# A change to a kernel

A Trainium2 kernel in Tile for eight cores. Each change is traced through the code before it is run; then its result is given, and at the end why.

## The inputs

From the reference program:

~~~python
D_MODEL = 1024
BATCH = 1
SEQ = 512
DEPTH = 1
GRID_W = 64
CTX_LEN = 256
N_MIXERS = 2
RMS_EPS = 1e-6
HG_HEADS = 8
HG_KDIM = D_MODEL // HG_HEADS
HG_VDIM = D_MODEL // HG_HEADS
HG_CHUNK = 64
N_HG = (DEPTH + N_MIXERS - 1) // N_MIXERS
S5_GROUP = 16
S5_GROUPS = D_MODEL // S5_GROUP
S5_STATE = 64
S5_EIG_MAX = -1e-4
S5_DT_MIN = 1e-3
S5_DT_MAX = 1e-1
N_S5 = DEPTH // N_MIXERS
N_EXPERTS = 32
TOP_K = 4
D_FF = D_MODEL
SWIGLU_ALPHA = 1.702
SWIGLU_LIMIT = 7.0
MOE_BLOCK = 128
kernel_name = "hybrid_hgrn2_s5_moe_prefix_dit"
F32 = jnp.float32
_drawn_inputs = setup_float32
def setup_float32(seed: int = 0) -> dict:
    key = jax.random.key(0)
    keys = iter(jax.random.split(key, 40))
    def normal(shape, scale):
        return jax.random.normal(next(keys), shape, F32) * scale
    def gain(shape):
        return 1.0 + normal(shape, 0.02)
    d, g, p, gc = D_MODEL, S5_GROUPS, S5_STATE, S5_GROUP
    n_idx = jnp.arange(p, dtype=F32)
    return {
        "x": normal((BATCH, SEQ, d), 1.0),
        "c": normal((BATCH, d), 1.0),
        "ctx": normal((BATCH, CTX_LEN, d), 1.0),
        "c_ctx": normal((d,), 1.0),
        "mod_w": normal((DEPTH, d, 6 * d), d ** -0.5),
        "mod_b": normal((DEPTH, 6 * d), 0.02),
        "norm1_g": gain((DEPTH, d)),
        "norm2_g": gain((DEPTH, d)),
        "hg_w_in": normal((N_HG, d, 5 * d), d ** -0.5),
        "hg_lb_logits": normal((N_HG + 1, 2, d), 0.1),
        "hg_norm_g": gain((N_HG, d)),
        "hg_w_out": normal((N_HG, d, d), d ** -0.5),
        "s5_a_re": -0.5 + normal((N_S5, 2, g, p), 0.01),
        "s5_a_im": math.pi * n_idx + normal((N_S5, 2, g, p), 0.01),
        "s5_log_dt": jax.random.uniform(next(keys), (N_S5, 2, g), F32, math.log(S5_DT_MIN), math.log(S5_DT_MAX)),
        "s5_b_re": normal((N_S5, g, p, gc), (2 * gc) ** -0.5),
        "s5_b_im": normal((N_S5, g, p, gc), (2 * gc) ** -0.5),
        "s5_c_re": normal((N_S5, 2, g, gc, p), p ** -0.5),
        "s5_c_im": normal((N_S5, 2, g, gc, p), p ** -0.5),
        "s5_d": normal((N_S5, d), 1.0),
        "s5_w_glu": normal((N_S5, d, 2 * d), d ** -0.5),
        "s5_b_glu": normal((N_S5, 2 * d), 0.02),
        "router_w": normal((DEPTH, d, N_EXPERTS), d ** -0.5),
        "router_b": normal((DEPTH, N_EXPERTS), 0.01),
        "moe_w1": normal((DEPTH, N_EXPERTS, d, 2 * D_FF), d ** -0.5),
        "moe_b1": normal((DEPTH, N_EXPERTS, 2 * D_FF), 0.02),
        "moe_w2": normal((DEPTH, N_EXPERTS, D_FF, d), D_FF ** -0.5),
        "moe_b2": normal((DEPTH, N_EXPERTS, d), 0.02),
        "final_g": gain((d,)),
    }
def setup_float32(seed=0):
    import zlib
    import numpy as np
    out = dict(_drawn_inputs(seed))
    spreads = {}
    factors = {'ctx': 3.467,
     'hg_lb_logits': 5.943,
     'router_b': 2.955,
     'moe_b1': 6.654,
     'moe_b2': 8.0,
     'final_g': 2.726}
    for name, (base, spread) in spreads.items():
        noise = np.random.default_rng([zlib.crc32(name.encode()), seed]).standard_normal(out[name].shape)
        drawn = base * np.exp(spread * noise) if base else spread * noise
        out[name] = jnp.asarray(drawn.astype(out[name].dtype))
    for name, factor in factors.items():
        out[name] = (out[name] * factor).astype(out[name].dtype)
    return out
def setup_inputs():
    return {k: jnp.asarray(v).astype(jnp.bfloat16) for k, v in setup_float32(0).items()}
~~~

## The kernel

This version passes the check below. Parts that the changes do not touch are left out, as marked.

~~~python
from concourse import mybir
import concourse.bass as bass
BF = mybir.dt.bfloat16
F32 = mybir.dt.float32
I32 = mybir.dt.int32
ALU = mybir.AluOpType
ACT = mybir.ActivationFunctionType
AX = mybir.AxisListType
ET = mybir.EngineType
G8 = [list(range(8))]
EPS = 1e-6
def input_shard_spec():
    ab = ("core_a", "core_b")
    abh = ("core_a", "core_b", "hbm")
    return {
        "mod_w": (None, None, abh),
        "mod_b": (None, abh),
        "moe_w1": (None, ab, None, None),
        "moe_b1": (None, ab, None),
        "moe_w2": (None, ab, "hbm", None),
    }
def kernel(tc, ins, outs):
    nc = tc.nc
    V, S, P, T = nc.vector, nc.scalar, nc.gpsimd, nc.tensor
    pid = nc.partition_id()
    half = pid % 2
    ftab = nc.dram_tensor("ftab", [512, 1024], BF, kind="Internal")
    ytab = nc.dram_tensor("ytab", [640, 1024], BF, kind="Internal")
    def coll(dst, src, **kw):
        with tc.collective(replica_groups=G8, shared_outs=[dst], sems=1) as cc:
            inc = cc.remote_dma_broadcast_einops(dst, src, remote_sem=cc.sems[0], **kw)
            cc.wait_inc(cc.sems[0], inc, acquire=[dst])
    def bc(ap, shape):
        return ap.to_broadcast(shape)
    with tc.sbuf_pool(name="const", bufs=1) as cp, \
# ... lines 36 to 38 left out
        def ps(dt=F32):
            return pp.tile([128, 512 if dt == F32 else 1024], dt, name="ps", tag="ps")
        W1, W2 = {}, {}
        def alloc_expert(e, pool):
            W1[e] = pool.tile([128, 8, 2, 512], BF, name=f"w1_{e}", tag="w1")
            W2[e] = pool.tile([128, 4, 1024], BF, name=f"w2_{e}", tag="w2")
        def load_pieces(e, i0=0, i1=12):
            src = ins["moe_w1"][0, e].rearrange("(k p) (g c) -> p k g c", p=128, g=2)
            src2 = ins["moe_w2"][0, e].rearrange("(k p) n -> p k n", p=128)
            for i in range(i0, i1):
                if i < 8:
                    k, g = (i % 4) * 2, i // 4
                    nc.sync.dma_start(out=W1[e][:, k:k + 2, g, :],
                                      in_=src[:, k:k + 2, g, bass.ds(half * 512, 512)])
                else:
                    nc.sync.dma_start(out=W2[e][:, i - 8, :], in_=src2[:, i - 8, :])
        def load_expert(e, pool):
            alloc_expert(e, pool)
            load_pieces(e)
        ones_m = cp.tile([128, 128], BF, name="ones_m")
        V.memset(ones_m[:], 1.0)
        epsc = cp.tile([128, 1], F32, name="epsc")
        V.memset(epsc[:], EPS)
        ident = cp.tile([128, 128], BF, name="ident")
        P.affine_select(out=ident[:], in_=ones_m[:], pattern=[[-1, 128]], compare_op=ALU.is_equal,
                        fill=0.0, base=0, channel_multiplier=1)
        identf = cp.tile([128, 128], F32, name="identf")
        P.tensor_copy(identf[:], ident[:])
        vecb = cp.tile([128, 21], F32, name="vecb")
        n1g, n2g, hng = vecb[:, 0:8], vecb[:, 8:16], vecb[:, 16:17]
        mods = cp.tile([128, 8, 12], F32, name="mods")
        modv = mods[:].rearrange("p r (j a) -> p (r j) a", a=2)
        sh1, sc1, g1 = modv[:, 0:8], modv[:, 8:16], modv[:, 16:24, 0]
        sh2, sc2, g2 = modv[:, 24:32, 0], modv[:, 32:40, 0], modv[:, 40:48, 0]
        b2 = cp.tile([32, 1024], BF, name="b2")
        b1t = cp.tile([128, 2, 512], BF, name="b1t")
        fgr = cp.tile([128, 512], BF, name="fgr")
        tri = cp.tile([128, 128], BF, name="tri")
        iod = cp.tile([128, 256], BF, name="iod")
        sel16 = cp.tile([128, 16], BF, name="sel16")
        sele = cp.tile([128, 8, 128], BF, name="sele")
        rc = cp.tile([128, 4, 8, 5], BF, name="rc")
        basep = cp.tile([128, 1], F32, name="basep")
        negm = cp.tile([128, 1], F32, name="negm")
        pairm = cp.tile([128, 2, 64], F32, name="pairm")
        selt = cp.tile([128, 4, 64], BF, name="selt")
        htok = cp.tile([128, 512], F32, name="htok")
        g2r = cp.tile([128, 512], F32, name="g2r")
        wT = cp.tile([32, 64], BF, name="wT")
        wd = cp.tile([64, 4, 2, 8], F32, name="wd")
        wo = cp.tile([128, 4, 8], F32, name="wo")
        def col(ap, n):
            return ap.to_broadcast([128, n])
        with tc.sbuf_pool(name="front", bufs=1) as fp:
            r8 = lambda ap: ap.rearrange("(k p) -> k p", p=128)
            zt = fp.tile([128, 1024], BF, name="zt")
            V.memset(zt[:], 0.0)
            V.memset(b1t[:], 0.0)
            stga = fp.tile([22, 128], BF, name="stga")
            stgb = fp.tile([21, 128], BF, name="stgb")
            nc.scalar.dma_start(out=stga[0:8, :], in_=r8(ins["c"][0]))
            nc.scalar.dma_start(out=stga[8:16, :], in_=r8(ins["c_ctx"][:]))
            nc.scalar.dma_start(out=stga[16:22, :], in_=r8(ins["mod_b"][0]))
            modw = fp.tile([128, 8, 768], BF, name="modw", tag="modw")
            mws = ins["mod_w"][0].rearrange("(k p) n -> p k n", p=128)
            for j in range(0, 768, 256):
                nc.sync.dma_start(out=modw[:, :, j:j + 256], in_=mws[:, :, j:j + 256])
            xr = fp.tile([128, 6, 1024], BF, name="xr", tag="xr")
# ... lines 107 to 117 left out
            at = [fp.tile([128, 12], F32, name=f"at{d}") for d in range(2)]
            smask = [fp.tile([128, 12, 64], BF, name=f"smask{d}") for d in range(2)]
# ... lines 120 to 133 left out
            S.preload_act_table_set("natural_log_exp_and_others")
            def sigmoid(dst, zc, tmp):
                S.activation(tmp, zc, ACT.Exp, scale=-1.0)
                S.activation(tmp, tmp, ACT.Ln, bias=1.0)
                S.activation(dst, tmp, ACT.Exp, scale=-1.0)
            vps = ps(BF)
            T.transpose(vps[:, 0:22], stga[:], ident[0:22, 0:22])
            veca = fp.tile([128, 22], F32, name="veca")
            V.tensor_copy(veca[:], vps[:, 0:22])
            cc_ = fp.tile([128, 16], F32, name="cc_")
            V.tensor_scalar(out=cc_[:], in0=veca[:, 0:16], scalar1=-80.0, scalar2=None, op0=ALU.max)
            sg_c = fp.tile([128, 16], F32, name="sg_c")
            sigmoid(sg_c[:], cc_[:], cc_[:])
            sc_b = fp.tile([128, 4, 8], BF, name="sc_b")
            scf = sc_b[:].rearrange("p a k -> p (a k)")
            V.tensor_tensor(out=sg_c[:], in0=sg_c[:], in1=veca[:, 0:16], op=ALU.mult)
            V.tensor_copy(scf[:, 0:16], sg_c[:])
            V.tensor_tensor(out=scf[:, 16:32], in0=sg_c[:], in1=scf[:, 0:16], op=ALU.subtract)
            mps = ps()
            for j in range(6):
                for k in range(8):
                    T.matmul(mps[:, j * 4:j * 4 + 4], lhsT=modw[:, k, j * 128:(j + 1) * 128], rhs=sc_b[:, :, k],
                             start=(k == 0), stop=(k == 7))
            mod_mine = fp.tile([128, 6, 2], F32, name="mod_mine")
# ... lines 158 to 161 left out
            win = fp.tile([128, 8, 5, 128], BF, name="win")
# ... lines 163 to 167 left out
            xo = fp.tile([64, 1024], BF, name="xo")
            nc.sync.dma_start(out=xo[:], in_=ins["x"][0, bass.ds(pid * 64, 64), :])
            wout = fp.tile([128, 8, 1024], BF, name="wout")
# ... lines 171 to 173 left out
            rwb = fp.tile([128, 8, 32], BF, name="rwb")
            nc.sync.dma_start(out=rwb[:], in_=ins["router_w"][0].rearrange("(k p) e -> p k e", p=128))
            rbb = fp.tile([64, 32], BF, name="rbb")
# ... lines 177 to 189 left out
            ssq = fp.tile([128, 6], F32, name="ssq")
            rst = fp.tile([128, 6], F32, name="rst")
            xpl = [ps(BF) for _ in range(4)]
            xpc = [ps(BF) for _ in range(2)]
            for t in range(6):
# ... lines 195 to 198 left out
                if t in (1, 3):
                    junkv = fp.tile([128, 1024], BF, name="junkv")
                    V.scalar_tensor_tensor(out=junkv[:], in0=xr[:, t, :], scalar=1.0, in1=xr[:, t, :], op0=ALU.mult,
                                           op1=ALU.mult, accum_out=ssq[:, t:t + 1])
                else:
                    junk = fp.tile([128, 1024], BF, name="junk", tag="sqx")
                    S.activation(junk[:], xr[:, t, :], ACT.Square, accum_out=ssq[:, t:t + 1])
            Rb = fp.tile([128, 768], F32, name="Rb")
            Rps = [ps(), ps()]
            for i, (t0, t1) in enumerate(((0, 4), (4, 6))):
                S.activation(rst[:, t0:t1], ssq[:, t0:t1], ACT.Ln, scale=1.0 / 1024, bias=epsc[:])
                S.activation(rst[:, t0:t1], rst[:, t0:t1], ACT.Exp, scale=-0.5)
                for t in range(t0, t1):
                    T.matmul(Rps[i][:, (t - t0) * 128:(t - t0 + 1) * 128], lhsT=col(rst[:, t:t + 1], 128), rhs=identf[:],
                             start=True, stop=True)
                S.activation(Rb[:, t0 * 128:t1 * 128], Rps[i][:, 0:(t1 - t0) * 128], ACT.Copy)
            vpb = ps(BF)
            T.transpose(vpb[:, 0:21], stgb[:], ident[0:21, 0:21])
            V.tensor_copy(vecb[:], vpb[:, 0:21])
            lb0, lb1 = vecb[:, 17:19], vecb[:, 19:21]
            lbm = fp.tile([128, 2], F32, name="lbm")
            V.tensor_tensor(out=lbm[:], in0=lb0, in1=lb1, op=ALU.max)
            lbe = fp.tile([128, 2, 2], F32, name="lbe")
            V.tensor_tensor(out=lbe[:], in0=vecb[:, 17:21].rearrange("p (l d) -> p l d", d=2),
                            in1=bc(lbm[:].rearrange("p (o d) -> p o d", o=1), [128, 2, 2]), op=ALU.subtract)
            S.activation(lbe[:], lbe[:], ACT.Exp)
            lbs = fp.tile([128, 2], F32, name="lbs")
            V.tensor_tensor(out=lbs[:], in0=lbe[:, 0], in1=lbe[:, 1], op=ALU.add)
            V.reciprocal(lbs[:], lbs[:])
            omb = fp.tile([128, 2], F32, name="omb")
            V.tensor_tensor(out=omb[:], in0=lbe[:, 1], in1=lbs[:], op=ALU.mult)
            lb = fp.tile([128, 2], F32, name="lb")
            V.tensor_tensor(out=lb[:], in0=lbe[:, 0], in1=lbs[:], op=ALU.mult)
            nomb = fp.tile([128, 2], F32, name="nomb")
            V.tensor_scalar(out=nomb[:], in0=omb[:], scalar1=-1.0, scalar2=None, op0=ALU.mult)
            s1 = fp.tile([128, 8, 2], F32, name="s1")
            V.scalar_tensor_tensor(out=s1[:], in0=sc1, scalar=1.0,
                                   in1=bc(n1g.rearrange("p (k o) -> p k o", o=1), [128, 8, 2]),
                                   op0=ALU.add, op1=ALU.mult)
            shb = fp.tile([128, 8, 2, 2], BF, name="shb")
            V.tensor_copy(shb[:, :, 0, :], sh1)
            V.tensor_tensor(out=shb[:, :, 1, :], in0=sh1, in1=shb[:, :, 0, :], op=ALU.subtract)
            s2 = fp.tile([128, 8], F32, name="s2")
            xT = fp.tile([128, 8, 768], BF, name="xT")
            tmpc = fp.tile([128, 8, 256], F32, name="tmpc", tag="modw")
            for k in range(8):
                V.scalar_tensor_tensor(out=xT[:, k, 0:512], in0=xpl[k // 2][:, (k % 2) * 512:(k % 2) * 512 + 512],
                                       scalar=s1[:, k, 0:1], in1=Rb[:, 0:512], op0=ALU.mult, op1=ALU.mult)
                S.activation(tmpc[:, k, :], xpc[k // 4][:, (k % 4) * 256:(k % 4) * 256 + 256], ACT.Copy,
                             scale=s1[:, k, 1:2])
                P.tensor_tensor(out=xT[:, k, 512:768], in0=tmpc[:, k, :], in1=Rb[:, 512:768], op=ALU.mult)
            V.scalar_tensor_tensor(out=s2[:], in0=sc2, scalar=1.0, in1=n2g, op0=ALU.add, op1=ALU.mult)
            bia = fp.tile([128, 5, 2], F32, name="bia")
            def bias_of(g0, g1_):
                bps = ps()
                for g in range(g0, g1_):
                    for k in range(8):
                        T.matmul(bps[:, (g - g0) * 4:(g - g0) * 4 + 4], lhsT=win[:, k, g, :],
                                 rhs=shb[:, k].rearrange("p a b -> p (a b)"), start=(k == 0), stop=(k == 7))
                bpv = bps[:, 0:(g1_ - g0) * 4].rearrange("p (g a b) -> p g a b", a=2, b=2)
                V.tensor_copy(bia[:, g0:g1_], bpv[:, :, 0])
                V.tensor_tensor(out=bia[:, g0:g1_], in0=bia[:, g0:g1_], in1=bpv[:, :, 1], op=ALU.add)
            def proj(g, lo, hi):
                p = ps()
                for k in range(8):
                    T.matmul(p[:, 0:hi - lo], lhsT=win[:, k, g, :], rhs=xT[:, k, lo:hi], start=(k == 0), stop=(k == 7))
                return p
            def clampz(dst, p, g, a, n):
                V.tensor_scalar(out=dst, in0=p[:, 0:n], scalar1=bia[:, g, a:a + 1], scalar2=-80.0, op0=ALU.add, op1=ALU.max)
            zc = [fp.tile([128, 768], F32, name=f"zc{d}") for d in range(2)]
            zq = fp.tile([128, 512], F32, name="zq", tag="zq")
            zg = fp.tile([128, 512], F32, name="zg", tag="zt")
            sgm = [fp.tile([128, 768], F32, name=f"sgm{d}") for d in range(2)]
            lf = zc
            kk = [fp.tile([128, 768], BF, name=f"kk{d}") for d in range(2)]
            qp = [fp.tile([128, 512], BF, name=f"qp{d}") for d in range(2)]
            kp = [fp.tile([128, 768], BF, name=f"kp{d}") for d in range(2)]
            kpT = [fp.tile([128, 6, 128], BF, name=f"kpT{d}") for d in range(2)]
            Aall = [fp.tile([128, 12], F32, name=f"A{d}") for d in range(2)]
            ee = [fp.tile([128, 768], BF, name=f"ee{d}") for d in range(2)]
            eq = [fp.tile([128, 512], BF, name=f"eq{d}") for d in range(2)]
            orders = [[8, 9, 10, 11] + list(range(8)), [11, 10, 9, 8] + list(range(7, -1, -1))]
            bdl = fp.tile([128, 4, 768], F32, name="bdl", tag="xr")
            ref, lst = (31, 32), (63, 0)
            def gate_act(d):
                sigmoid(sgm[d][:], zc[d][:], zc[d][:])
                S.activation(lf[d][:], sgm[d][:], ACT.Ln, scale=omb[:, d:d + 1], bias=lb[:, d:d + 1])
                P.tensor_scalar(out=kk[d][:], in0=sgm[d][:], scalar1=nomb[:, d:d + 1], scalar2=omb[:, d:d + 1],
                                op0=ALU.mult, op1=ALU.add)
            def bview(d):
                return bdl[:, d * 2, :].rearrange("p (c t) -> p c t", t=64)
            def dview(d):
                return bdl[:, d * 2 + 1, :].rearrange("p (c t) -> p c t", t=64)
            def scan(d):
                bf_, sm = bdl[:, d * 2, :], smask[d][:].rearrange("p c t -> p (c t)")
                if d == 0:
                    V.tensor_tensor_scan(bf_, sm, lf[d][:], 0.0, ALU.mult, ALU.add)
                else:
                    V.tensor_tensor_scan(bf_[:, ::-1], sm[:, ::-1], lf[d][:, ::-1], 0.0, ALU.mult, ALU.add)
            def delta(d):
                V.tensor_tensor(out=dview(d), in0=bview(d), in1=bc(bview(d)[:, :, ref[d]:ref[d] + 1], [128, 12, 64]),
                                op=ALU.subtract)
                S.activation(ee[d][:], bdl[:, d * 2 + 1, :], ACT.Exp, scale=-1.0)
                S.activation(eq[d][:], bdl[:, d * 2 + 1, 0:512], ACT.Exp)
            def chunk_decay(d):
                def setA(dst, src, n):
                    V.tensor_tensor(out=at[d][:, dst:dst + n], in0=bview(d)[:, dst:dst + n, ref[d]],
                                    in1=dview(d)[:, src:src + n, lst[d]], op=ALU.add)
                if d == 0:
                    setA(9, 8, 3)
                    setA(0, 11, 1)
                    setA(1, 0, 7)
                else:
                    setA(8, 9, 3)
                    setA(7, 8, 1)
                    setA(0, 1, 7)
                S.activation(Aall[d][:], at[d][:], ACT.Exp)
            def kprime(d):
                V.tensor_tensor(out=kp[d][:], in0=kk[d][:], in1=ee[d][:], op=ALU.mult)
                tp = ps(BF)
                for t in range(6):
                    T.transpose(tp[:, t * 128:(t + 1) * 128], kp[d][:, t * 128:(t + 1) * 128], ident[:])
                S.activation(kpT[d][:].rearrange("p t c -> p (t c)"), tp[:, 0:768], ACT.Copy)
# ... lines 322 to 337 left out
            def silu(dst, z, nm, tag):
                e_ = fp.tile([128, 512], F32, name=nm, tag=tag)
                S.activation(e_[:], z, ACT.Exp, scale=-1.0)
                P.tensor_scalar(out=e_[:], in0=e_[:], scalar1=1.0, scalar2=1.0, op0=ALU.add, op1=ALU.mult)
                def fin_():
                    V.reciprocal(e_[:], e_[:])
                    V.tensor_tensor(out=dst, in0=z, in1=e_[:], op=ALU.mult)
                return fin_
            qs = fp.tile([128, 512], BF, name="qs")
            q_div = silu(qs[:], zq[:], "eq_", "sqx")
            vv = fp.tile([128, 6, 128], BF, name="vv")
# ... lines 349 to 359 left out
            vb = fp.tile([128, 2, 128], F32, name="vb")
# ... lines 361 to 371 left out
            ucx = [ps(), ps()]
            ul = [[ps(), ps()], None]
            def Uap(d, c):
                hh = c % 2
                if c >= 8:
                    i = d * 2 + (c - 8) // 2
                    return ucx[hh][:, i * 128:(i + 1) * 128]
                return ul[d][hh][:, (c // 2) * 128:(c // 2 + 1) * 128]
            def Umm(d):
                for c in orders[d][:-1]:
                    sl = slice((c % 2) * 64, (c % 2) * 64 + 64)
                    T.matmul(Uap(d, c), lhsT=kpT[d][sl, c // 2, :], rhs=vv[sl, c // 2, :], start=True, stop=True)
            X = [[fp.tile([128, 128], F32, name=f"X{d}{i}") for i in range(2)] for d in range(2)]
            Tst = [fp.tile([128, 8, 128], BF, name=f"T{d}", tag=("win", "xT")[d]) for d in range(2)]
            scs = fp.tile([128, 2, 4, 64], BF, name="scs")
            def step(d, i):
                c = orders[d][i]
                A = Aall[d][:, c:c + 1]
                Xi, Xo = X[d][i % 2], X[d][(i + 1) % 2]
                if c < 8:
                    if d == 0 or i % 2 == 0:
                        S.activation(Tst[d][:, c, :], Xi[:], ACT.Copy, scale=A)
                    else:
                        P.tensor_scalar(out=Tst[d][:, c, :], in0=Xi[:], scalar1=A, scalar2=None, op0=ALU.mult)
                if i == 0:
                    V.tensor_copy(Xo[:], Uap(d, c))
                elif i < 11:
                    V.scalar_tensor_tensor(out=Xo[:], in0=Xi[:], scalar=A, in1=Uap(d, c), op0=ALU.mult, op1=ALU.add)
# ... lines 400 to 405 left out
            gs = fp.tile([128, 512], F32, name="gs", tag="sgm0")
            g_div = silu(gs[:], zg[:], "eg_", "junkv")
            cmask = fp.tile([128, 2, 4, 64], BF, name="cmask")
# ... lines 409 to 415 left out
            sel = fp.tile([128, 8, 16], BF, name="sel")
# ... lines 417 to 423 left out
            for i in range(2):
                P.tensor_tensor(out=pairm[:, i, :], in0=identf[:, 0:64], in1=identf[:, 64:128], op=ALU.add)
            rwf = fp.tile([128, 8, 32], F32, name="rwf")
            P.tensor_copy(rwf[:], rwb[:])
# ... lines 428 to 447 left out
            op_ = [ps(), ps()]
            first = [True, True]
            for c in range(8):
                hh = c % 2
# ... lines 452 to 462 left out
            o_sb = fp.tile([128, 4, 2, 64], F32, name="o_sb", tag="zq")
            osq = fp.tile([128, 4, 2, 64], BF, name="osq", tag="osq")
# ... lines 465 to 472 left out
            lno = fp.tile([128, 512], F32, name="lno", tag="sqx")
            S.activation(lno[:], msp[:], ACT.Ln, scale=1.0 / 128, bias=epsc[:])
            S.activation(lno[:], lno[:], ACT.Exp, scale=-0.5)
            og = fp.tile([128, 512], BF, name="og", tag="osq")
            V.tensor_tensor(out=og[:], in0=o_sb[:].rearrange("p c h t -> p (c h t)"), in1=lno[:], op=ALU.mult)
            V.tensor_reduce(out=sel16[:], in_=sel[:].rearrange("p r u -> p u r"), axis=AX.X, op=ALU.max)
            P.memset(selt[:], 0.0)
            for t in range(4):
                P.tensor_copy(selt[:, t, :].rearrange("p (u t) -> p t u", t=4)[:, t, :], sel16[:])
            oa = fp.tile([128, 8, 64], BF, name="oa")
            coll(oa[:], og[:], rearrange="R p (S s) -> S p R s")
            hT = fp.tile([128, 8, 64], F32, name="hT", tag="xr")
            xt = ps(BF)
            for k in range(8):
                T.transpose(xt[:, k * 64:(k + 1) * 64], xo[:, k * 128:(k + 1) * 128], ident[0:64, 0:64])
            V.tensor_copy(hT[:].rearrange("p k s -> p (k s)"), xt[:, 0:512])
            s2r = fp.tile([128, 512], F32, name="s2r", tag="Rb")
            sh2r = fp.tile([128, 512], F32, name="sh2r", tag="modw")
            for src, dst in ((s2[:], s2r), (sh2, sh2r), (g2, g2r)):
                rp = ps()
                for k in range(8):
                    T.matmul(rp[(k // 4) * 64:(k // 4) * 64 + 64, (k % 4) * 128:(k % 4) * 128 + 128],
                             lhsT=col(src[:, k:k + 1], 64), rhs=identf[:], start=True, stop=True)
                S.activation(dst[:], rp[:], ACT.Copy)
            rb2 = fp.tile([64, 32], F32, name="rb2")
            rp = ps()
            for k in range(8):
                T.matmul(rp[0:64, 0:32], lhsT=col(sh2[:, k:k + 1], 64), rhs=rwf[:, k, :], start=(k == 0), stop=(k == 7))
            V.tensor_tensor(out=rb2[:], in0=rp[0:64, 0:32], in1=rbb[:], op=ALU.add)
# ... lines 502 to 504 left out
            for m in range(8):
                for h in range(8):
                    T.matmul(yp[:, m * 64:(m + 1) * 64], lhsT=wout[:, h, m * 128:(m + 1) * 128], rhs=oa[:, h, :],
                             start=(h == 0), stop=(h == 7))
            k1b = lambda ap: bc(ap.rearrange("p (k o) -> p k o", o=1), [128, 8, 64])
            yt = fp.tile([128, 8, 64], F32, name="yt", tag="zc0")
            V.tensor_tensor(out=yt[:], in0=yp[:].rearrange("p (k s) -> p k s", s=64), in1=k1b(g1), op=ALU.mult)
            V.tensor_tensor(out=hT[:], in0=hT[:], in1=yt[:], op=ALU.add)
            hsq_ = fp.tile([128, 8, 64], BF, name="hsq_", tag="sgm1")
            S.activation(hsq_[:], hT[:], ACT.Square)
            hs2 = fp.tile([128, 8, 64], F32, name="hs2", tag="zc1")
            V.tensor_tensor(out=hs2[:], in0=hT[:], in1=k1b(s2[:]), op=ALU.mult)
            rsp = ps()
            for i in range(2):
# ... lines 519 to 528 left out
            r2 = fp.tile([128, 1], F32, name="r2")
            S.activation(r2[:], rsp[:, 0:1], ACT.Ln, scale=1.0 / 1024, bias=epsc[:])
            S.activation(r2[:], r2[:], ACT.Exp, scale=-0.5)
            lg = fp.tile([64, 32], F32, name="lg")
            V.scalar_tensor_tensor(out=lg[:], in0=lp[0:64, 0:32], scalar=r2[0:64, :], in1=rb2[:], op0=ALU.mult, op1=ALU.add)
            mx = fp.tile([64, 8], F32, name="mx")
            V.max(mx[:], lg[:])
            nmx = fp.tile([64, 1], F32, name="nmx")
            V.tensor_scalar(out=nmx[:], in0=mx[:, 0:1], scalar1=-1.0, scalar2=None, op0=ALU.mult)
            ex = fp.tile([64, 32], F32, name="ex")
            S.activation(ex[:], lg[:], ACT.Exp, bias=nmx[:])
            ft = fp.tile([128, 512], F32, name="ft", tag="sgm0")
            V.scalar_tensor_tensor(out=ft[:], in0=hps[:], scalar=r2[:], in1=s2r[:], op0=ALU.mult, op1=ALU.mult)
            exm = fp.tile([64, 32], F32, name="exm")
            V.scalar_tensor_tensor(out=exm[:], in0=lg[:], scalar=mx[:, 3:4], in1=ex[:], op0=ALU.is_ge, op1=ALU.mult)
            es = fp.tile([64, 1], F32, name="es")
            V.tensor_reduce(out=es[:], in_=exm[:], axis=AX.X, op=ALU.add)
            V.reciprocal(es[:], es[:])
            V.tensor_scalar(out=wd[:], in0=bc(exm[:].rearrange("p (g o e) -> p g o e", o=1, e=8), [64, 4, 2, 8]),
                            scalar1=es[:], scalar2=None, op0=ALU.mult)
            ftok = fp.tile([128, 512], BF, name="ftok", tag="win")
            V.tensor_tensor(out=ftok[:], in0=ft[:], in1=sh2r[:], op=ALU.add)
            S.activation(htok[:], hps[:], ACT.Copy)
            S.preload_act_table_set("sigmoid_and_others")
            fv = ftab[:].rearrange("(r s) (h c) -> r h s c", r=8, h=2)
            with tc.collective(replica_groups=G8, shared_outs=[wo[:], fv], sems=2) as cc:
                i0 = cc.remote_dma_broadcast_einops(wo[:], wd[:].rearrange("p g d e -> p (g d e)"), remote_sem=cc.sems[0],
                                                    rearrange="R (u t) (S e) -> S (R u) t e", sizes=dict(t=4))
                i1 = cc.remote_dma_broadcast_einops(fv, ftok[:], remote_sem=cc.sems[1],
                                                    repeat="R (h s) c -> S R h s c", sizes=dict(h=2))
                cc.wait_inc(cc.sems[0], i0, acquire=[wo[:]])
                cc.wait_inc(cc.sems[1], i1, acquire=[fv])
            wb = fp.tile([64, 32], BF, name="wb")
            V.tensor_copy(wb[:].rearrange("p (g e) -> p g e", e=8), wd[:, :, 0, :])
            wtp = ps(BF)
            T.transpose(wtp[0:32, 0:64], wb[:], ident[0:64, 0:64])
            V.tensor_copy(wT[:], wtp[0:32, 0:64])
        with tc.sbuf_pool(name="wB", bufs=3) as wpb, tc.sbuf_pool(name="mid", bufs=1) as mp, \
                tc.sbuf_pool(name="moe", bufs=1) as xp:
            M = mp.tile([128, 4, 8], F32, name="M")
            V.tensor_scalar(out=M[:], in0=wo[:], scalar1=0.0, scalar2=None, op0=ALU.is_gt)
            pre = mp.tile([128, 5, 8], F32, name="pre")
# ... lines 571 to 573 left out
            totb = mp.tile([128, 8], BF, name="totb")
# ... lines 575 to 578 left out
            pos = mp.tile([128, 4, 8], F32, name="pos")
# ... lines 580 to 585 left out
            cnt = mp.tile([1, 8], I32, name="cnt")
            V.tensor_copy(cnt[:], cps[0:1, 8:16])
            gix, six, wsx = {}, {}, {}
            FIX = [None]
            def xt_(shape, dt, name, tag, bufs):
                d = FIX[0]
                if d is None:
                    return xp.tile(shape, dt, name=name, tag=tag, bufs=bufs)
                if name not in d:
                    d[name] = xp.tile(shape, dt, name=name, tag=tag + "x", bufs=1)
                return d[name]
            def ps_(nm, dt=F32):
                d = FIX[0]
                if d is None:
                    return ps(dt)
                if nm not in d:
                    d[nm] = ps(dt)
                return d[nm]
            def mkidx(es_, c0, nc_, tag):
                n = len(es_)
                w = 128 * nc_
                ip = ps_("hp0")
                if c0:
                    pc = xt_([128, 4, n], F32, "pc", "pc", 1)
                    V.tensor_scalar(out=pc[:], in0=pos[:, :, es_[0]:es_[0] + n], scalar1=-128.0 * c0, scalar2=None,
                                    op0=ALU.add)
                else:
                    pc = pos[:, :, es_[0]:es_[0] + n]
                for i, e in enumerate(es_):
                    Pd = xt_([128, 4, w], BF, "Pd%d" % nc_, "Pd%d" % nc_, 2)
                    for t in range(4):
                        V.tensor_scalar(out=Pd[:, t, :], in0=iod[:, 0:w],
                                                          scalar1=pc[:, t, i:i + 1], scalar2=None, op0=ALU.is_equal)
                    for c in range(nc_):
                        o = (c * n + i) * 5
                        for t in range(4):
                            T.matmul(ip[:, o:o + 5], lhsT=Pd[:, t, c * 128:c * 128 + 128], rhs=rc[:, t, e, :],
                                     start=(t == 0), stop=(t == 3))
                m = n * nc_
                iv = xt_([128, m, 5], F32, "iv", "iv" + tag, 1)
                V.tensor_copy(iv[:].rearrange("p n f -> p (n f)"), ip[:, 0:m * 5])
                t2 = xt_([128, m], F32, "t2", "t2" + tag, 1)
                V.tensor_tensor(out=t2[:], in0=iv[:, :, 0], in1=iv[:, :, 1], op=ALU.add)
                gi = xt_([128, m], I32, "gi", "gi" + tag, 1)
                V.tensor_copy(gi[:], t2[:])
                V.scalar_tensor_tensor(out=t2[:], in0=iv[:, :, 2], scalar=negm[:], in1=t2[:], op0=ALU.mult, op1=ALU.add)
                si = xt_([128, m], I32, "si", "si" + tag, 1)
                V.tensor_scalar(out=si[:], in0=t2[:], scalar1=basep[:], scalar2=None, op0=ALU.add)
                ws = xt_([128, m], F32, "ws", "ws" + tag, 1)
                V.tensor_tensor(out=ws[:], in0=iv[:, :, 3], in1=iv[:, :, 4], op=ALU.add)
                for c in range(nc_):
                    for i, e in enumerate(es_):
                        j = c * n + i
                        gix[e, c0 + c], six[e, c0 + c], wsx[e, c0 + c] = gi[:, j:j + 1], si[:, j:j + 1], ws[:, j:j + 1]
                return gi
            XG, XE, AC, AT = {}, {}, {}, {}
            gl = xp.tile([128, 512], F32, name="gl")
            sg = xp.tile([128, 512], F32, name="sg")
            li = xp.tile([128, 512], F32, name="li")
            xg_ = [xp.tile([128, 1024], BF, name=f"xg{i}") for i in range(3)]
            xe_ = [xp.tile([128, 8, 128], BF, name=f"xe{i}") for i in range(3)]
            ac_ = [xp.tile([128, 512], BF, name=f"ac{i}") for i in range(3)]
            aT_ = [xp.tile([128, 4, 128], BF, name=f"aT{i}") for i in range(3)]
            ye_ = [xp.tile([128, 1024], BF, name=f"ye{i}") for i in range(2)]
            def stG(e, c):
                xg = XG[e, c] = xg_[e % 2 if c == 0 else 2]
                P.indirect_dma_start(xg[:], None, ftab[:], bass.IndirectOffsetOnAxis(ap=gix[e, c], axis=0))
            def stT(e, c):
                xg = XG[e, c]
                tp = ps_("tp", BF)
                for k in range(8):
                    T.transpose(tp[:, k * 128:(k + 1) * 128], xg[:, k * 128:(k + 1) * 128], ident[:])
                xe = XE[e, c] = xe_[e % 2 if c == 0 else 2]
                V.tensor_copy(xe[:].rearrange("p k s -> p (k s)"), tp[:])
            def up(e, c, g):
                hp = ps_("hp%d" % g)
                T.matmul(hp[:], lhsT=sele[:, e, :], rhs=b1t[:, g, :], start=True, stop=False)
                for k in range(8):
                    T.matmul(hp[:], lhsT=XE[e, c][:, k, :], rhs=W1[e][:, k, g, :], start=False, stop=(k == 7))
                return hp
            def stA(e, c):
                hp = up(e, c, 0)
                V.tensor_scalar(out=gl[:], in0=hp[:], scalar1=7.0, scalar2=None, op0=ALU.min)
                S.activation(sg[:], gl[:], ACT.Sigmoid, scale=1.702)
                V.tensor_tensor(out=gl[:], in0=gl[:], in1=sg[:], op=ALU.mult)
                hp = up(e, c, 1)
                V.tensor_scalar(out=li[:], in0=hp[:], scalar1=7.0, scalar2=-7.0, op0=ALU.min, op1=ALU.max)
                ac = AC[e, c] = ac_[e % 2 if c == 0 else 2]
                V.scalar_tensor_tensor(out=ac[:], in0=li[:], scalar=1.0, in1=gl[:], op0=ALU.add, op1=ALU.mult)
            def stB0(e, c):
                ac = AC[e, c]
                ap_ = ps_("tp", BF)
                for j in range(4):
                    T.transpose(ap_[:, j * 128:(j + 1) * 128], ac[:, j * 128:(j + 1) * 128], ident[:])
                aT = AT[e, c] = aT_[e % 2 if c == 0 else 2]
                V.tensor_copy(aT[:].rearrange("p j s -> p (j s)"), ap_[:, 0:512])
            def stB1(e, c):
                aT = AT[e, c]
                ye = ye_[(e + c) % 2]
                for h in range(2):
                    y2 = ps_("hp%d" % h)
                    for j in range(4):
                        T.matmul(y2[:], lhsT=aT[:, j, :], rhs=W2[e][:, j, h * 512:(h + 1) * 512],
                                 start=(j == 0), stop=(j == 3))
                    S.activation(ye[:, h * 512:(h + 1) * 512], y2[:], ACT.Copy, scale=wsx[e, c])
                P.indirect_dma_start(ytab[:], bass.IndirectOffsetOnAxis(ap=six[e, c], axis=0), ye[:], None,
                                     compute_op=ALU.add)
            mkidx([0], 0, 2, "s")
            stG(0, 0)
            gi1 = mkidx([1, 2], 0, 2, "t")
            stG(1, 0)
            stG(0, 1)
            stT(0, 0)
# ... lines 699 to 702 left out
            N = {}
            def guard(e, c):
                return tc.If(N[e] > 128 * c)
            XF = {}
            def more(e, c):
                with guard(e, c):
                    mkidx([e], c, 1, "x")
                    stG(e, c)
                    stT(e, c)
                    stA(e, c)
                    stB0(e, c)
                    stB1(e, c)
                    if c < 3:
                        more(e, c + 1)
            def extraA(e):
                FIX[0] = XF
                with guard(e, 1):
                    stT(e, 1)
                    stA(e, 1)
                FIX[0] = None
            def extraB(e):
                FIX[0] = XF
                with guard(e, 1):
                    stB0(e, 1)
                    stB1(e, 1)
                    more(e, 2)
                FIX[0] = None
# ... lines 730 to 754 left out
            yr = wpa.tile([128, 4, 1024], BF, name="yr", tag="w2")
# ... lines 756 to 765 left out
            hf = mp.tile([128, 512], F32, name="hf")
            V.tensor_tensor(out=hf[:], in0=fin[:], in1=g2r[:], op=ALU.mult)
            V.tensor_tensor(out=hf[:], in0=hf[:], in1=htok[:], op=ALU.add)
            hsq = mp.tile([128, 512], BF, name="hsq")
            hss = mp.tile([128, 1], F32, name="hss")
# ... lines 771 to 773 left out
            r3 = mp.tile([128, 1], F32, name="r3")
            S.activation(r3[:], ssp[:, 0:1], ACT.Ln, scale=1.0 / 1024, bias=epsc[:])
            S.activation(r3[:], r3[:], ACT.Exp, scale=-0.5)
            ob = [mp.tile([128, 256], BF, name=f"ob{i}") for i in range(2)]
# ... lines 778 to 780 left out
            oall = wpa.tile([128, 4, 1024], BF, name="oall", tag="w2")
# ... lines 782 to 789 left out
~~~

## The check

Each version is built for the chip and then run in the instruction-level simulator with its race detector on. The run must end, and the outputs must be finite and agree with the reference within bounds. A version can fail by a data race, a semaphore race, a deadlock, NaN or inf, wrong values, a read of memory that it has not written, or a refusal by the build. The simulator fills memory that was never written with NaN and refuses most reads of bytes that still belong to an earlier tile. Tile gives a tile its slot at its first write; tiles of one tag take their slots in the order in which the code first writes them, while other ready work may be reordered; a deadlock over slots is found when the kernel is built.

## Change 1, to the kernel above

~~~diff
--- before.py
+++ after.py
@@ -38,6 +38,10 @@
             tc.manual_schedule(engines={ET.PE, ET.Activation, ET.DVE, ET.Pool, ET.SP}):
         def ps(dt=F32):
             return pp.tile([128, 512 if dt == F32 else 1024], dt, name="ps", tag="ps")
+        def warm(n):
+            p = ps()
+            for _ in range(n):
+                T.matmul(p[:], lhsT=ones_m[:], rhs=zb[:], start=True, stop=True)
         W1, W2 = {}, {}
         def alloc_expert(e, pool):
             W1[e] = pool.tile([128, 8, 2, 512], BF, name=f"w1_{e}", tag="w1")
@@ -57,6 +61,8 @@
             load_pieces(e)
         ones_m = cp.tile([128, 128], BF, name="ones_m")
         V.memset(ones_m[:], 1.0)
+        zb = cp.tile([128, 512], BF, name="zb")
+        V.memset(zb[:], 0.0)
         epsc = cp.tile([128, 1], F32, name="epsc")
         V.memset(epsc[:], EPS)
         ident = cp.tile([128, 128], BF, name="ident")
@@ -96,9 +102,9 @@
             V.memset(b1t[:], 0.0)
             stga = fp.tile([22, 128], BF, name="stga")
             stgb = fp.tile([21, 128], BF, name="stgb")
-            nc.scalar.dma_start(out=stga[0:8, :], in_=r8(ins["c"][0]))
+            nc.sync.dma_start(out=stga[0:8, :], in_=r8(ins["c"][0]))
             nc.scalar.dma_start(out=stga[8:16, :], in_=r8(ins["c_ctx"][:]))
-            nc.scalar.dma_start(out=stga[16:22, :], in_=r8(ins["mod_b"][0]))
+            P.dma_start(out=stga[16:22, :], in_=r8(ins["mod_b"][0]))
             modw = fp.tile([128, 8, 768], BF, name="modw", tag="modw")
             mws = ins["mod_w"][0].rearrange("(k p) n -> p k n", p=128)
             for j in range(0, 768, 256):
@@ -136,6 +142,7 @@
                 S.activation(tmp, zc, ACT.Exp, scale=-1.0)
                 S.activation(tmp, tmp, ACT.Ln, bias=1.0)
                 S.activation(dst, tmp, ACT.Exp, scale=-1.0)
+            warm(7)
             vps = ps(BF)
             T.transpose(vps[:, 0:22], stga[:], ident[0:22, 0:22])
             veca = fp.tile([128, 22], F32, name="veca")
@@ -149,6 +156,7 @@
             V.tensor_tensor(out=sg_c[:], in0=sg_c[:], in1=veca[:, 0:16], op=ALU.mult)
             V.tensor_copy(scf[:, 0:16], sg_c[:])
             V.tensor_tensor(out=scf[:, 16:32], in0=sg_c[:], in1=scf[:, 0:16], op=ALU.subtract)
+            warm(9)
             mps = ps()
             for j in range(6):
                 for k in range(8):
@@ -187,6 +195,9 @@
             for e in range(2):
                 load_expert(e, wpa)
             alloc_expert(2, wpa)
+            vpb = ps(BF)
+            T.transpose(vpb[:, 0:21], stgb[:], ident[0:21, 0:21])
+            V.tensor_copy(vecb[:], vpb[:, 0:21])
             ssq = fp.tile([128, 6], F32, name="ssq")
             rst = fp.tile([128, 6], F32, name="rst")
             xpl = [ps(BF) for _ in range(4)]
@@ -212,25 +223,6 @@
                     T.matmul(Rps[i][:, (t - t0) * 128:(t - t0 + 1) * 128], lhsT=col(rst[:, t:t + 1], 128), rhs=identf[:],
                              start=True, stop=True)
                 S.activation(Rb[:, t0 * 128:t1 * 128], Rps[i][:, 0:(t1 - t0) * 128], ACT.Copy)
-            vpb = ps(BF)
-            T.transpose(vpb[:, 0:21], stgb[:], ident[0:21, 0:21])
-            V.tensor_copy(vecb[:], vpb[:, 0:21])
-            lb0, lb1 = vecb[:, 17:19], vecb[:, 19:21]
-            lbm = fp.tile([128, 2], F32, name="lbm")
-            V.tensor_tensor(out=lbm[:], in0=lb0, in1=lb1, op=ALU.max)
-            lbe = fp.tile([128, 2, 2], F32, name="lbe")
-            V.tensor_tensor(out=lbe[:], in0=vecb[:, 17:21].rearrange("p (l d) -> p l d", d=2),
-                            in1=bc(lbm[:].rearrange("p (o d) -> p o d", o=1), [128, 2, 2]), op=ALU.subtract)
-            S.activation(lbe[:], lbe[:], ACT.Exp)
-            lbs = fp.tile([128, 2], F32, name="lbs")
-            V.tensor_tensor(out=lbs[:], in0=lbe[:, 0], in1=lbe[:, 1], op=ALU.add)
-            V.reciprocal(lbs[:], lbs[:])
-            omb = fp.tile([128, 2], F32, name="omb")
-            V.tensor_tensor(out=omb[:], in0=lbe[:, 1], in1=lbs[:], op=ALU.mult)
-            lb = fp.tile([128, 2], F32, name="lb")
-            V.tensor_tensor(out=lb[:], in0=lbe[:, 0], in1=lbs[:], op=ALU.mult)
-            nomb = fp.tile([128, 2], F32, name="nomb")
-            V.tensor_scalar(out=nomb[:], in0=omb[:], scalar1=-1.0, scalar2=None, op0=ALU.mult)
             s1 = fp.tile([128, 8, 2], F32, name="s1")
             V.scalar_tensor_tensor(out=s1[:], in0=sc1, scalar=1.0,
                                    in1=bc(n1g.rearrange("p (k o) -> p k o", o=1), [128, 8, 2]),
@@ -248,6 +240,22 @@
                              scale=s1[:, k, 1:2])
                 P.tensor_tensor(out=xT[:, k, 512:768], in0=tmpc[:, k, :], in1=Rb[:, 512:768], op=ALU.mult)
             V.scalar_tensor_tensor(out=s2[:], in0=sc2, scalar=1.0, in1=n2g, op0=ALU.add, op1=ALU.mult)
+            lb0, lb1 = vecb[:, 17:19], vecb[:, 19:21]
+            lbm = fp.tile([128, 2], F32, name="lbm")
+            V.tensor_tensor(out=lbm[:], in0=lb0, in1=lb1, op=ALU.max)
+            lbe = fp.tile([128, 2, 2], F32, name="lbe")
+            V.tensor_tensor(out=lbe[:], in0=vecb[:, 17:21].rearrange("p (l d) -> p l d", d=2),
+                            in1=bc(lbm[:].rearrange("p (o d) -> p o d", o=1), [128, 2, 2]), op=ALU.subtract)
+            S.activation(lbe[:], lbe[:], ACT.Exp)
+            lbs = fp.tile([128, 2], F32, name="lbs")
+            V.tensor_tensor(out=lbs[:], in0=lbe[:, 0], in1=lbe[:, 1], op=ALU.add)
+            V.reciprocal(lbs[:], lbs[:])
+            omb = fp.tile([128, 2], F32, name="omb")
+            V.tensor_tensor(out=omb[:], in0=lbe[:, 1], in1=lbs[:], op=ALU.mult)
+            lb = fp.tile([128, 2], F32, name="lb")
+            V.tensor_tensor(out=lb[:], in0=lbe[:, 0], in1=lbs[:], op=ALU.mult)
+            nomb = fp.tile([128, 2], F32, name="nomb")
+            V.tensor_scalar(out=nomb[:], in0=omb[:], scalar1=-1.0, scalar2=None, op0=ALU.mult)
             bia = fp.tile([128, 5, 2], F32, name="bia")
             def bias_of(g0, g1_):
                 bps = ps()
@@ -337,12 +345,8 @@
             delta(0)
             def silu(dst, z, nm, tag):
                 e_ = fp.tile([128, 512], F32, name=nm, tag=tag)
-                S.activation(e_[:], z, ACT.Exp, scale=-1.0)
-                P.tensor_scalar(out=e_[:], in0=e_[:], scalar1=1.0, scalar2=1.0, op0=ALU.add, op1=ALU.mult)
-                def fin_():
-                    V.reciprocal(e_[:], e_[:])
-                    V.tensor_tensor(out=dst, in0=z, in1=e_[:], op=ALU.mult)
-                return fin_
+                sigmoid(e_[:], z, e_[:])
+                return lambda: V.tensor_tensor(out=dst, in0=z, in1=e_[:], op=ALU.mult)
             qs = fp.tile([128, 512], BF, name="qs")
             q_div = silu(qs[:], zq[:], "eq_", "sqx")
             vv = fp.tile([128, 6, 128], BF, name="vv")
@@ -369,6 +373,26 @@
                                 in1=bc(vb[:, a:a + 1, :], [128, t1 - t0, 128]), op=ALU.add)
             chunk_decay(0)
             clampz(zg[:], pg, 4, 0, 512)
+            rwf = fp.tile([128, 8, 32], F32, name="rwf")
+            P.tensor_copy(rwf[:], rwb[:])
+            hT = fp.tile([128, 8, 64], F32, name="hT", tag="xr")
+            xt = ps(BF)
+            for k in range(8):
+                T.transpose(xt[:, k * 64:(k + 1) * 64], xo[:, k * 128:(k + 1) * 128], ident[0:64, 0:64])
+            V.tensor_copy(hT[:].rearrange("p k s -> p (k s)"), xt[:, 0:512])
+            s2r = fp.tile([128, 512], F32, name="s2r", tag="Rb")
+            sh2r = fp.tile([128, 512], F32, name="sh2r", tag="modw")
+            for src, dst in ((s2[:], s2r), (sh2, sh2r), (g2, g2r)):
+                rp = ps()
+                for k in range(8):
+                    T.matmul(rp[(k // 4) * 64:(k // 4) * 64 + 64, (k % 4) * 128:(k % 4) * 128 + 128],
+                             lhsT=col(src[:, k:k + 1], 64), rhs=identf[:], start=True, stop=True)
+                S.activation(dst[:], rp[:], ACT.Copy)
+            rb2 = fp.tile([64, 32], F32, name="rb2")
+            rp = ps()
+            for k in range(8):
+                T.matmul(rp[0:64, 0:32], lhsT=col(sh2[:, k:k + 1], 64), rhs=rwf[:, k, :], start=(k == 0), stop=(k == 7))
+            V.tensor_tensor(out=rb2[:], in0=rp[0:64, 0:32], in1=rbb[:], op=ALU.add)
             ucx = [ps(), ps()]
             ul = [[ps(), ps()], None]
             def Uap(d, c):
@@ -423,8 +447,6 @@
                             fill=0.0, base=0, channel_multiplier=1)
             for i in range(2):
                 P.tensor_tensor(out=pairm[:, i, :], in0=identf[:, 0:64], in1=identf[:, 64:128], op=ALU.add)
-            rwf = fp.tile([128, 8, 32], F32, name="rwf")
-            P.tensor_copy(rwf[:], rwb[:])
             step(0, 4)
             chunk_decay(1)
             step(0, 5)
@@ -445,6 +467,10 @@
                 step(1, j)
                 if j == 5:
                     V.tensor_tensor(out=scs[:], in0=scv, in1=cmask[:], op=ALU.mult)
+            V.tensor_reduce(out=sel16[:], in_=sel[:].rearrange("p r u -> p u r"), axis=AX.X, op=ALU.max)
+            P.memset(selt[:], 0.0)
+            for t in range(4):
+                P.tensor_copy(selt[:, t, :].rearrange("p (u t) -> p t u", t=4)[:, t, :], sel16[:])
             op_ = [ps(), ps()]
             first = [True, True]
             for c in range(8):
@@ -475,30 +501,8 @@
             S.activation(lno[:], lno[:], ACT.Exp, scale=-0.5)
             og = fp.tile([128, 512], BF, name="og", tag="osq")
             V.tensor_tensor(out=og[:], in0=o_sb[:].rearrange("p c h t -> p (c h t)"), in1=lno[:], op=ALU.mult)
-            V.tensor_reduce(out=sel16[:], in_=sel[:].rearrange("p r u -> p u r"), axis=AX.X, op=ALU.max)
-            P.memset(selt[:], 0.0)
-            for t in range(4):
-                P.tensor_copy(selt[:, t, :].rearrange("p (u t) -> p t u", t=4)[:, t, :], sel16[:])
             oa = fp.tile([128, 8, 64], BF, name="oa")
             coll(oa[:], og[:], rearrange="R p (S s) -> S p R s")
-            hT = fp.tile([128, 8, 64], F32, name="hT", tag="xr")
-            xt = ps(BF)
-            for k in range(8):
-                T.transpose(xt[:, k * 64:(k + 1) * 64], xo[:, k * 128:(k + 1) * 128], ident[0:64, 0:64])
-            V.tensor_copy(hT[:].rearrange("p k s -> p (k s)"), xt[:, 0:512])
-            s2r = fp.tile([128, 512], F32, name="s2r", tag="Rb")
-            sh2r = fp.tile([128, 512], F32, name="sh2r", tag="modw")
-            for src, dst in ((s2[:], s2r), (sh2, sh2r), (g2, g2r)):
-                rp = ps()
-                for k in range(8):
-                    T.matmul(rp[(k // 4) * 64:(k // 4) * 64 + 64, (k % 4) * 128:(k % 4) * 128 + 128],
-                             lhsT=col(src[:, k:k + 1], 64), rhs=identf[:], start=True, stop=True)
-                S.activation(dst[:], rp[:], ACT.Copy)
-            rb2 = fp.tile([64, 32], F32, name="rb2")
-            rp = ps()
-            for k in range(8):
-                T.matmul(rp[0:64, 0:32], lhsT=col(sh2[:, k:k + 1], 64), rhs=rwf[:, k, :], start=(k == 0), stop=(k == 7))
-            V.tensor_tensor(out=rb2[:], in0=rp[0:64, 0:32], in1=rbb[:], op=ALU.add)
             V.tensor_copy(W1[2][0:1, 0, 0, 0:1], oa[0:1, 0, 0:1])
             load_pieces(2, 0, 6)
             yp = ps()
@@ -514,6 +518,7 @@
             S.activation(hsq_[:], hT[:], ACT.Square)
             hs2 = fp.tile([128, 8, 64], F32, name="hs2", tag="zc1")
             V.tensor_tensor(out=hs2[:], in0=hT[:], in1=k1b(s2[:]), op=ALU.mult)
+            warm(6)
             rsp = ps()
             for i in range(2):
                 for k in range(8):
@@ -537,8 +542,6 @@
             V.tensor_scalar(out=nmx[:], in0=mx[:, 0:1], scalar1=-1.0, scalar2=None, op0=ALU.mult)
             ex = fp.tile([64, 32], F32, name="ex")
             S.activation(ex[:], lg[:], ACT.Exp, bias=nmx[:])
-            ft = fp.tile([128, 512], F32, name="ft", tag="sgm0")
-            V.scalar_tensor_tensor(out=ft[:], in0=hps[:], scalar=r2[:], in1=s2r[:], op0=ALU.mult, op1=ALU.mult)
             exm = fp.tile([64, 32], F32, name="exm")
             V.scalar_tensor_tensor(out=exm[:], in0=lg[:], scalar=mx[:, 3:4], in1=ex[:], op0=ALU.is_ge, op1=ALU.mult)
             es = fp.tile([64, 1], F32, name="es")
@@ -546,23 +549,21 @@
             V.reciprocal(es[:], es[:])
             V.tensor_scalar(out=wd[:], in0=bc(exm[:].rearrange("p (g o e) -> p g o e", o=1, e=8), [64, 4, 2, 8]),
                             scalar1=es[:], scalar2=None, op0=ALU.mult)
+            ft = fp.tile([128, 512], F32, name="ft", tag="sgm0")
+            V.scalar_tensor_tensor(out=ft[:], in0=hps[:], scalar=r2[:], in1=s2r[:], op0=ALU.mult, op1=ALU.mult)
             ftok = fp.tile([128, 512], BF, name="ftok", tag="win")
             V.tensor_tensor(out=ftok[:], in0=ft[:], in1=sh2r[:], op=ALU.add)
             S.activation(htok[:], hps[:], ACT.Copy)
             S.preload_act_table_set("sigmoid_and_others")
             fv = ftab[:].rearrange("(r s) (h c) -> r h s c", r=8, h=2)
-            with tc.collective(replica_groups=G8, shared_outs=[wo[:], fv], sems=2) as cc:
-                i0 = cc.remote_dma_broadcast_einops(wo[:], wd[:].rearrange("p g d e -> p (g d e)"), remote_sem=cc.sems[0],
-                                                    rearrange="R (u t) (S e) -> S (R u) t e", sizes=dict(t=4))
-                i1 = cc.remote_dma_broadcast_einops(fv, ftok[:], remote_sem=cc.sems[1],
-                                                    repeat="R (h s) c -> S R h s c", sizes=dict(h=2))
-                cc.wait_inc(cc.sems[0], i0, acquire=[wo[:]])
-                cc.wait_inc(cc.sems[1], i1, acquire=[fv])
+            coll(wo[:], wd[:].rearrange("p g d e -> p (g d e)"), rearrange="R (u t) (S e) -> S (R u) t e", sizes=dict(t=4))
+            coll(fv, ftok[:], repeat="R (h s) c -> S R h s c", sizes=dict(h=2))
             wb = fp.tile([64, 32], BF, name="wb")
             V.tensor_copy(wb[:].rearrange("p (g e) -> p g e", e=8), wd[:, :, 0, :])
             wtp = ps(BF)
             T.transpose(wtp[0:32, 0:64], wb[:], ident[0:64, 0:64])
             V.tensor_copy(wT[:], wtp[0:32, 0:64])
+            warm(10)
         with tc.sbuf_pool(name="wB", bufs=3) as wpb, tc.sbuf_pool(name="mid", bufs=1) as mp, \
                 tc.sbuf_pool(name="moe", bufs=1) as xp:
             M = mp.tile([128, 4, 8], F32, name="M")
@@ -692,9 +693,11 @@
                                      compute_op=ALU.add)
             mkidx([0], 0, 2, "s")
             stG(0, 0)
+            warm(6)
             gi1 = mkidx([1, 2], 0, 2, "t")
             stG(1, 0)
             stG(0, 1)
+            warm(4)
             stT(0, 0)
             P.tensor_copy(W1[2][0:1, 4, 1, 0:1], gi1[0:1, 0:1])
             load_pieces(2, 6)
~~~

### Trace

1. The hunks, in order.
   - `warm(n)`: one "ps" bank, n matmuls of `ones_m` by `zb`.
   - `zb`: new const tile, [128, 512] bf16, memset to zero.
   - Two `stga` loads move to the SP and Pool queues.
   - `warm(7)` and `warm(9)`, before `vps` and before `mps`.
   - `vpb` transpose and `vecb` copy move ahead of `ssq`. The lower-bound block (`lbm` to `nomb`) moves after `s2`.
   - `silu` now uses `sigmoid` in place of add and reciprocal.
   - `rwf`, `hT` (tag "xr"), `s2r` (tag "Rb"), `sh2r` (tag "modw"), `g2r` and `rb2` move from after `coll(oa[:], og[:], ...)` to just after `clampz(zg...)`, before `ucx`.
   - `sel16` and `selt` move before `op_`.
   - `warm(6)` before `rsp`; `ft` moves after `wd`.
   - The two-semaphore collective becomes two `coll` calls.
   - `warm(10)`, `warm(6)`, `warm(4)` near the expert phase.

2. `warm`: are its operands legal and written? `lhsT=ones_m[:]` is [128, 128] bf16 in SBUF and `rhs=zb[:]` is [128, 512] bf16; the output is 512 fp32, 2048 bytes, exactly one bank. Both are memset on DVE before the first call. For `warm(7)`, trips 0, 3 and 6 all overwrite with `start=True`, and nobody reads `p`. The engine is the same for all seven, and the Trainium skill's PSUM page says matmuls land in issue order. The values are 0, so no inf arises.

3. `zb` adds 512 x 2 = 1024 bytes per partition. The total cannot be formed from the printed lines, and the growth is small.

4. `stga` loads: rows 0:8, 8:16 and 16:22 come from three queues and are disjoint. `T.transpose(vps[:, 0:22], stga[:], ...)` reads all 22, and Tile makes it wait on each writer. No cast is involved: source and destination are bf16.

5. `vpb` early: does the bank count jam? In order come `vpb`, four `xpl`, two `xpc`, two `Rps`. That is nine requests, but `V.tensor_copy(vecb[:], vpb[:, 0:21])` is written before the others and ends `vpb`. At most eight are then live, the same peak as before the change without `vpb`. `stgb` is loaded in left-out lines; its tile is declared well above, and the old reader was later on the same data.

6. Lower-bound block: who reads `omb`, `lb`, `nomb` first? `gate_act(d)` does, and its calls stand after its definition, which is below the new place. `s1` needs `n1g` in `vecb`, written even earlier now. `lbe` reads `vecb[:, 17:21]`. Every name has its writer first.

7. `silu`: with `sigmoid(e_[:], z, e_[:])` the chain is exp(-z), ln(1+.), exp(-.). At z = -80, exp(80) is about 5.5e34, finite in fp32. At z = 30, ln(1 + 1e-13) is 0 and the result is 1. In-place ACT work goes through Tile's tracking. The returned callable is still called as `q_div` and `g_div`. Values agree with silu.

8. Hoisted block, `hT`. The pool is `tc.sbuf_pool(name="front", bufs=1)`, so tag "xr" has one slot. Its tiles are `xr`, then `bdl = fp.tile([128, 4, 768], F32, name="bdl", tag="xr")`, then `hT`. Question: is `bdl` finished when `hT` is first written by `V.tensor_copy(hT[:]..., xt[:, 0:512])`?
   - `bdl` holds four planes of 768: planes 0 and 1 for d=0, planes 2 and 3 for d=1.
   - Before the hoist stand `delta(0)` and `chunk_decay(0)`, which finish d=0.
   - The direction d=1 is read in `chunk_decay(1)`, whose `setA` reads `bview(d)[:, dst:dst + n, ref[d]]` and `dview(d)[:, src:src + n, lst[d]]`: planes 2 and 3 of `bdl`.
   - The hunk around `rwf` prints `step(0, 4)`, `chunk_decay(1)`, `step(0, 5)`, which come after `Umm`, `ucx` and the steps, hence after the hoisted block.
   So three DVE reads of `bdl` are written after `hT`'s first write.

9. Consequence for the slot. The release of `bdl` depends on all its accessors, including `chunk_decay(1)`. `hT` takes the slot at its first write, on DVE, so that copy needs the release. `tc.manual_schedule(engines={ET.PE, ET.Activation, ET.DVE, ET.Pool, ET.SP})` names DVE, the engine of both. In written order the copy stands in front of the three `setA` adds. The copy waits for the release, the release waits for the adds, and the adds stand behind the copy.

10. Could reordering escape this? If DVE ran `chunk_decay(1)` ahead of the `hT` copy the cycle would open, but the schedule is manual on every compute engine. In the version before, `hT` was allocated after `coll(oa[:], og[:], ...)`, past `chunk_decay(1)`, so the same tag was safe there. Nothing in the diff changes the tag of `hT` or `bdl`.

11. The other tags moved with it: `s2r` on "Rb" follows the last `Rb` read in the `xT` loop, and `sh2r` on "modw" follows `tmpc`, read in that same loop. Both predecessors are finished above. `rwf` is written by Pool from `rwb` before `rb2`'s matmuls read it. Only "xr" has a live predecessor.

12. `sel16` and `selt`: `sel` is filled in left-out lines following its allocation, before the new place. `ft` on "sgm0" still follows `gs`, and `ftok` follows `ft`. Two `coll` calls each have their own semaphore and acquire their own destination. The later `warm` banks have no readers and are released after their matmuls.

13. Weighing: the one fault is the one-slot "xr" tag, where `hT` is first written while `bdl` has later readers on the same in-order engine. It holds on every schedule that keeps written order and is met at build, before any value exists. The forecast is a deadlock over slots, reported when the kernel is built.

Verdict before the run: it deadlocks (chance of passing: 4 in 100).

### Result

The version deadlocked.

~~~text
concourse.bass_interp.DeadlockException: Deadlock detected!
Tile hT_685 (needed by I-695, InstTensorCopy from kernel.py::382) is waiting for a slot of tag 'xr' of pool 'front' (bufs=1); all of that tag's slots are held by bdl_482.
If the tiles on a line above must be live at the same time, raise bufs= for their tag or give some of them another tag.
Core 0, ins I-738, InstTensorTensor from kernel.py::395 deadlocked waiting for instruction I-695, InstTensorCopy from kernel.py::382 to start in instruction I-738
Core 0, ins I-761, InstTensorTensor from kernel.py::349 deadlocked waiting for instruction I-738, InstTensorTensor from kernel.py::395 to start in instruction I-761
Core 0, ins I-762, InstTensorTensor from kernel.py::426 deadlocked waiting for instruction I-761, InstTensorTensor from kernel.py::349 to complete in instruction I-762
Core 0, ins I-763, InstTensorCopy from kernel.py::421 deadlocked waiting for instruction I-762, InstTensorTensor from kernel.py::426 to start in instruction I-763
Core 0, ins I-764, InstTensorScalarPtr from kernel.py::423 deadlocked waiting for instruction I-763, InstTensorCopy from kernel.py::421 to complete in instruction I-764
Core 0, ins I-765, InstTensorScalarPtr from kernel.py::423 deadlocked waiting for instruction I-763, InstTensorCopy from kernel.py::421 to complete in instruction I-765
Core 0, ins I-765, InstTensorScalarPtr from kernel.py::423 deadlocked waiting for instruction I-764, InstTensorScalarPtr from kernel.py::423 to complete in instruction I-765
Core 0, ins I-766, InstTensorScalarPtr from kernel.py::423 deadlocked waiting for instruction I-764, InstTensorScalarPtr from kernel.py::423 to complete in instruction I-766
Core 0, ins I-767, InstTensorTensor from kernels/tile_
~~~

## Trying a fix

Steps 8 and 9 found it: I-695 at line 382 is the `hT` copy, waiting for `bdl_482` on tag 'xr'; I-738 at line 395 fits a `setA` add. A repair needs another slot; `modw` has 12288 bytes, room for `hT` beside `sh2r`.

~~~diff
--- before.py
+++ after.py
@@ -376,5 +376,6 @@
             rwf = fp.tile([128, 8, 32], F32, name="rwf")
             P.tensor_copy(rwf[:], rwb[:])
-            hT = fp.tile([128, 8, 64], F32, name="hT", tag="xr")
+            hsh = fp.tile([128, 2, 512], F32, name="hsh", tag="modw")
+            hT = hsh[:, 0, :].rearrange("p (k s) -> p k s", s=64)
             xt = ps(BF)
             for k in range(8):
@@ -382,5 +383,5 @@
             V.tensor_copy(hT[:].rearrange("p k s -> p (k s)"), xt[:, 0:512])
             s2r = fp.tile([128, 512], F32, name="s2r", tag="Rb")
-            sh2r = fp.tile([128, 512], F32, name="sh2r", tag="modw")
+            sh2r = hsh[:, 1, :]
             for src, dst in ((s2[:], s2r), (sh2, sh2r), (g2, g2r)):
                 rp = ps()
~~~

The shared tile takes 4096 bytes of a 12288-byte slot whose last tile, `tmpc`, is read out by Pool in the `xT` loop, so no later reader blocks the copy and no space is added. Risk: `hT` is now a view, which left-out readers must accept. The old positions of the bank requests are untouched. Chance of passing: 80 in 100.

The patched version passed the check.

The run confirms that another slot for `hT` ends the deadlock and that the SBUF total fits; the patched version was not run on a chip. The cause's "I-738 at line 395 fits a `setA` add" is false: line 395 is the `rb2` add. The printed part of the message names no `setA` add; that those adds stand behind the `hT` copy on DVE is read from the code. "A repair needs another slot" is too strong: writing `hT` after `chunk_decay(1)` is another place to mend. The patch cures the fault and keeps the hoist; `hT` and `sh2r` now free their slot together.

## Why change 1 failed

The deciding rule comes from the check's text and the message: `bufs=1` gives a tag one slot, and a tile takes it at its first write, once the earlier tile is released. Before the change the first write of `hT` stood after `chunk_decay(1)` and `coll(oa[:], og[:], ...)`, so the adds that read `bdl` were already ahead of it on DVE.

On a chip. The build stops while the instructions are being ordered, so no program exists and nothing reaches a chip.

The trace in hindsight. The forecast was right, with the right cause. Steps 8 and 9 decided it. Step 10 correctly says that the old place, past `chunk_decay(1)`, protected the tag. Step 1 is false on one point that changes nothing here: `rwf` did not stand after `coll(oa[:], og[:], ...)` but just before `step(0, 4)`, ahead of it. Steps 5 (the load of `stgb`) and 12 (the filling of `sel`) rested on left-out lines. The first result settled the slot question. The patched version keeps `zb`, the `warm` calls, the new `silu`, the hoisted block and the split `coll` calls, so the check accepted those together; for a chip they are not run.

To carry over. When a block is moved earlier in a manually scheduled kernel, check for each tagged tile in it that the earlier tile whose slot it needs (with `bufs=1`, the tag's previous tile) has no access left that must wait for the tile's new first write, as any access written after it on the same in-order engine must.
